# A change to a kernel

A Trainium2 kernel in Tile. Each change is traced through the code before it is run; then its result is given, and at the end why.

## The inputs

From the reference program:

~~~python
D_MODEL = 1024
BATCH = 1
SEQ = 256
DEPTH = 2
HEAD_DIM = 128
MOBA_HEADS = 4
RET_HEADS = 4
MOBA_BLOCK = 256
MOBA_TOPK = 3
MOBA_QCHUNK = 32
RET_CHUNK = 128
CONV_WIDTH = 3
PEER_HEADS = 8
PEER_NKEYS = 128
PEER_NEXPERTS = PEER_NKEYS * PEER_NKEYS
PEER_TOPK = 16
PEER_DKEY = 256
PEER_TOKCHUNK = 128
ROPE_THETA = 10000.0
EPS = 1e-6
N_EVEN = (DEPTH + 1) // 2
N_ODD = DEPTH // 2
MOBA_W = MOBA_HEADS * HEAD_DIM
RET_W = RET_HEADS * HEAD_DIM
EVEN_SPLITS = (MOBA_W, MOBA_W, MOBA_W, RET_W, RET_W, RET_W, RET_W)
EVEN_IN = sum(EVEN_SPLITS)
EVEN_OUT_IN = MOBA_W + RET_W
DEPTH_2 = 1
CHUNK = 64
N_PREV_CHUNKS = 8
BAND = (N_PREV_CHUNKS + 1) * CHUNK
HEAD_DIM_2 = 64
N_HEADS_ATTN = 8
N_HEADS_RWKV = 8
D_ATTN = N_HEADS_ATTN * HEAD_DIM_2
D_RWKV = N_HEADS_RWKV * HEAD_DIM_2
REL_CLIP = 128
DECAY_LORA = 64
AAA_LORA = 64
MV_LORA = 32
GATE_LORA = 160
N_GROUPS = 4
EXPERTS_PER_GROUP = 8
N_EXPERTS = N_GROUPS * EXPERTS_PER_GROUP
TOP_K_IN_GROUP = 2
D_EXPERT = 256
D_PLE = 256
def setup_inputs(seed=0):
    out = dict(first_inputs(seed))
    for name, value in second_inputs(seed + 1).items():
        if name != "x":
            out[name + "_2"] = value
    return out
def setup_inputs(seed=0):
    import zlib
    import numpy as np
    out = dict(_drawn_inputs(seed))
    spreads = {}
    factors = {'norm_ffn': 3.673,
     'rel_bias_2': 28.765,
     'decay_up_2': 8.0,
     'aaa_base_2': 8.0,
     'k_k_2': 193.057,
     'k_a_2': 8.0,
     'r_k_2': 3.427,
     'gn_g_2': 32.141,
     'gn_b_2': 92.158,
     'w_branch_attn_2': 2.705,
     'router_grp_bias_2': 21.163,
     'router_exp_bias_2': 22.397}
    for name, (base, spread) in spreads.items():
        noise = np.random.default_rng([zlib.crc32(name.encode()), seed]).standard_normal(out[name].shape)
        drawn = base * np.exp(spread * noise) if base else spread * noise
        out[name] = __import__('jax').numpy.asarray(drawn.astype(out[name].dtype))
    for name, factor in factors.items():
        out[name] = (out[name] * factor).astype(out[name].dtype)
    return out
~~~

## The kernel

This version passes the check below. Parts that the changes do not touch are left out, as marked.

~~~python
from contextlib import ExitStack, nullcontext
import numpy as np
import concourse.bass as bass
import concourse.tile as tile
from concourse import mybir
F32 = mybir.dt.float32
F32R = mybir.dt.float32r
I32 = mybir.dt.int32
U32 = mybir.dt.uint32
BF16 = mybir.dt.bfloat16
F16 = mybir.dt.float16
AF = mybir.ActivationFunctionType
ALU = mybir.AluOpType
AX = mybir.AxisListType
PSUM = bass.MemoryType.PSUM
P = 128
S = 256
D = 1024
DK = D // P
# ... lines 20 to 23 left out
ALPHA = 2.0 ** 0.25
# ... lines 25 to 28 left out
RECTS = ((0, 2, 16), (2, 2, 8), (4, 4, 4), (8, 8, 2))
NCAND = 80
GATE_UNIT = 2.0 ** 14
SQRT = (-0.49999831, 0.37499936, -0.3139437, 0.27433988)
NO_SYNC = mybir.DependencyInfo(mybir.DependencyClass.NoSync, mybir.DependencyReason.DATA)
PACE = 5
TAIL = 2
# ... lines 36 to 41 stand in the diff
    A = dict(A)
    A["exp_gu_g"] = A["exp_gu"].rearrange("(g e) q p c -> g e q p c", g=4)
    A["exp_down_g"] = A["exp_down"].rearrange("(g e) f p c -> g e f p c", g=4)
    ctx = ExitStack()
    V = nc.vector
    ACT = nc.scalar
    def pool(name, bufs=1, side=None):
        return tc.tile_pool(name=name, bufs=bufs, side=side, reuse_waits="tile")
    const = ctx.enter_context(pool("const", 1))
    rawp = ctx.enter_context(pool("rawp", 4))
    wp = ctx.enter_context(pool("wp", 2))
    hp = ctx.enter_context(pool("hp", 1))
    xp = ctx.enter_context(pool("xp", 1))
    tinyp = ctx.enter_context(pool("tinyp", 3))
    mm_ps = ctx.enter_context(tc.tile_pool(name="mm_ps", bufs=2, space=PSUM))
    sm_ps = ctx.enter_context(tc.tile_pool(name="sm_ps", bufs=4, space=PSUM))
    banks = [0]
    def mmt(nm, side=None):
        banks[0] += 1
        return mm_ps.tile([P, 512], F32, tag=f"mm{banks[0] % 2 if side is None else side}", name=nm)
# ... lines 62 to 67 left out
    h = hp.tile([P, 2, D], F32, tag="h", name="h")
    for t in range(2):
        nc.sync.dma_start(h[:, t, :], A["x"][t * P:(t + 1) * P, :])
    ident = cload("ident", [P, P])
    gains = cload("gains", [P, 4, DK])
    iota = cload("iota", [P, P])
    conv = cload("conv", [P, 3, DK])
# ... lines 75 to 80 stand in the diff
            loads[:] = [nc.sync.dma_start(raw, src)]
        hi = (pool or wp).tile([P, 1024], F32R, tag=tag + "hi", name=tag + "hi")
        lo = (pool or wp).tile([P, 1024], F32R, tag=tag + "lo", name=tag + "lo")
        i = split(raw, hi, lo)
        for x, y in zip(i, behind or ()):
            tc.add_manual_dep(x.ins, y.ins.name, NO_SYNC, reason="behind")
        return hi, lo
# ... lines 88 to 90 left out
    def mm(o, l, r, start, stop):
        i = nc.tensor.matmul(o, l, r, start=start, stop=stop)
        per, n = paced
        if per and n // per < len(marks):
            tc.add_manual_dep(i.ins, marks[n // per].name, NO_SYNC, reason="pace")
# ... lines 96 to 101 left out
    def acc_t(o, w, xT, base, nk, n=P):
# ... lines 103 to 107 left out
    def proj_t(o, src, xT, n=P):
        acc_t(o, wload(src), xT, 0, DK, n)
    def proj_n(os_, srcs, xT, width=512):
        n = len(srcs)
        per = 1024 // width
        for g in range(n):
            w = wload(srcs[g])
            for part in range(2):
                for j in range(per):
                    k = per * g + j
                    ws = w[part][:, j * width:(j + 1) * width]
                    for t in range(2):
                        ts = slice(t * P, (t + 1) * P)
                        last = part == 1 and k == n * per - 1
                        mm(os_[t], xT[0][:, k, ts], ws, part == 0 and k == 0, last)
                        if part == 0:
                            mm(os_[t], xT[1][:, k, ts], ws, False, False)
    def rsqrt(r, v):
        n = v.shape[-1]
        ti = tinyp.tile([P, n], I32, tag="rsi", name="rsi")
        y, z, w, w2, p, q = [tinyp.tile([P, n], F32, tag=f"rst{i}", name="rst") for i in range(6)]
        def times_plus(o, a, b, c):
            if n == 1:
                return V.scalar_tensor_tensor(o, a, b, c, op0=ALU.mult, op1=ALU.add)
            V.tensor_tensor(o, a, b, op=ALU.mult)
            return V.tensor_tensor(o, o, c, op=ALU.add)
        V.tensor_scalar(ti, v.bitcast(I32), 1, None, op0=ALU.arith_shift_right)
        V.tensor_scalar(y.bitcast(I32), ti, -1.0, 1597463007.0, op0=ALU.mult, op1=ALU.add)
        V.tensor_tensor(z, y, v, op=ALU.mult)
        if n == 1:
            V.tensor_scalar(w, z, y, -1.0, op0=ALU.mult, op1=ALU.add)
        else:
            V.tensor_tensor(w, z, y, op=ALU.mult)
            V.tensor_scalar(w, w, -1.0, None, op0=ALU.add)
        V.tensor_tensor(w2, w, w, op=ALU.mult)
        V.tensor_scalar(p, w, SQRT[3], SQRT[2], op0=ALU.mult, op1=ALU.add)
        V.tensor_scalar(q, w, SQRT[1], SQRT[0], op0=ALU.mult, op1=ALU.add)
        V.tensor_tensor(z, w, y, op=ALU.mult)
        times_plus(p, p, w2, q)
        return times_plus(r, p, z, y)
# ... lines 148 to 151 left out
    def to_T(src, n, emit, bank=None):
        for k in range(n):
            ps = (bank or smt)("tp")
            for t in range(2):
                nc.tensor.transpose(ps[:, t * P:(t + 1) * P], src(t, k), ident)
            emit(k, ps[:, :S])
    def to_T1(src, emit):
        for q in range(2):
            ps = smt("tp")
            for j in range(4):
# ... lines 162 to 167 stand in the diff
        return slice(t * P, (t + 1) * P)
    class Scratch:
        def __init__(self, pool, tag="nhalf", bufs=2):
            self.pool, self.tag, self.bufs, self.n = pool, tag, bufs, 0
        def half(self):
            return self.pool.tile([P, 512], F32, tag=self.tag, name="nhalf", bufs=self.bufs)
        def row(self, i):
            return self.pool.tile([P, D], F32, tag=f"nrow{i}", name="nrow")
    class Rms:
        def __init__(self, gi, room):
            self.gi, self.room = gi, room
            self.xT = xtiles()
            self.ss = tinyp.tile([P, 2, 2], F32, tag="ss", name="ss")
        def late(self):
            return self.xT
        def half(self, t, n):
            ACT.activation(self.room.half(), h[:, t, half(n)], AF.Square, accum_out=self.ss[:, t, n:n + 1])
            if n == 1:
                self.finish(t, self.rstd(t))
        def rstd(self, t):
# ... lines 188 to 191 left out
            rsqrt(r, v)
            return r
        def finish(self, t, r):
            xn = self.room.row(t)
            for n in range(2):
                V.tensor_scalar(xn[:, half(n)], h[:, t, half(n)], r, None, op0=ALU.mult)
            self.transposed(t, xn)
        def transposed(self, t, x):
            def emit(q, ps):
                for j in range(4):
# ... lines 202 to 204 left out
                    ACT.activation(o[0], ps[:, j, :], AF.Copy, scale=g)
                    V.scalar_tensor_tensor(o[1], ps[:, j, :], g, o[0], op0=ALU.mult, op1=ALU.subtract)
            to_T1(x, emit)
    class Unscaled(Rms):
        def __init__(self, gi, room):
            Rms.__init__(self, gi, room)
            self.r = []
        def half(self, t, n):
            if n == 0:
                self.transposed(t, h[:, t, :])
            Rms.half(self, t, n)
        def finish(self, t, r):
            self.r.append(r)
# ... lines 218 to 238 stand in the diff
            for i in range(2):
# ... lines 240 to 246 stand in the diff
                def emit(q, ps):
                    evacuated[:] = split(ps, *[a[:, 4 * q:4 * q + 4, tok(t)] for a in self.xT])
                to_T1(h[:, t, :], emit)
                if self.parts:
                    ACT.copy(self.parts[0][:, t, :], h[:, t, :])
                    if t == 1:
                        for i in range(2):
                            V.tensor_tensor(self.parts[1][:, i, :], h[:, i, :], self.parts[0][:, i, :], op=ALU.subtract)
    class Entry(Ln):
        def __init__(self, room):
            self.room = room
            self.fn, *gb = [room.row(i) for i in range(3)]
            for dst, name in ((self.fn, "final_norm"), (gb[0], "lnr00"), (gb[1], "lnr01")):
                nc.sync.dma_start(dst, A[name].partition_broadcast(P))
            Ln.__init__(self, [room.row(3 + i) for i in range(2)], gb)
            self.ss = tinyp.tile([P, 2, 2], F32, tag="ss", name="ss")
        def half(self, t, n):
            ACT.activation(self.room.half(), h[:, t, half(n)], AF.Square, accum_out=self.ss[:, t, n:n + 1])
            V.tensor_tensor(self.y[t][:, half(n)], h[:, t, half(n)], self.fn[:, half(n)], op=ALU.mult)
            Ln.half(self, t, n)
# ... lines 267 to 271 left out
        def late(self):
# ... lines 273 to 275 left out
    def make_entry(room):
        return None if stop == "peer1" else Entry(room)
    def fresh(make):
        with pool("fresh") as fp:
            nxt = make(Scratch(fp))
            for t in range(2):
# ... lines 282 to 288 stand in the diff
                for j in range(2):
                    k = 2 * g + j
                    ws = w[part][:, j * 512:(j + 1) * 512]
                    first = g == order[0] and j == 0 and part == 0
                    last = g == order[-1] and j == 1 and part == 1
                    mm(os_[t][n], xT[0][:, k, tok(t)], ws, first, last)
                    if part == 0:
                        mm(os_[t][n], xT[1][:, k, tok(t)], ws, False, False)
        for g in order[:both]:
            for n in range(2):
                w = wload(src[n, g])
                for t in range(2):
                    block(w, g, n, t)
        late = {}
        for t in range(2):
# ... lines 304 to 310 stand in the diff
        def f(t, n, ps):
            V.tensor_tensor(h[:, t, half(n)], h[:, t, half(n)], ps, op=ALU.add)
            nxt.half(t, n)
        return f
    def softmax_rows(pool, sc, n, scale, prob, tagp):
        mx = tinyp.tile([P, n], F32, tag=tagp + "mx", name=tagp + "mx")
        V.tensor_reduce(mx, sc, axis=AX.X, op=ALU.max)
        V.tensor_scalar(mx, mx, -scale, None, op0=ALU.mult)
        sm = tinyp.tile([P, n], F32, tag=tagp + "sm", name=tagp + "sm")
        for i in range(n):
            ACT.activation(prob[:, i, :], sc[:, i, :], AF.Exp, bias=mx[:, i:i + 1], scale=scale,
# ... lines 322 to 325 left out
    def even_mixer(xr, gi):
        xT, rs = xr
        with pool("evo") as wo, pool("evn") as np_, pool("evp") as ep, pool("evw", 2) as ew:
# ... lines 329 to 335 left out
            def project(c):
                os_ = [mmt(f"ev{c}") for _ in range(2)]
                proj_n(os_, [A["even_w_in"][c, g] for g in range(4)], xT)
                return os_
            def rotated(c, tag):
# ... lines 341 to 343 left out
                for t in range(2):
                    raw = ew.tile([P, 4, 2, 64], F32, tag="rraw", name="rraw")
                    ACT.activation(raw.rearrange("p h r d -> p (h r d)"), os_[t], AF.Copy, scale=rs[t])
# ... lines 347 to 350 left out
                    V.tensor_tensor(ro, raw, cosb, op=ALU.mult)
                    for r in range(2):
                        V.tensor_tensor(tmp[:, :, r, :], raw[:, :, 1 - r, :],
# ... lines 354 to 360 left out
            def plain(c, tag):
                os_ = project(c)
                v = ep.tile([P, 2, 512], F32, tag=tag, name=tag)
                for t in range(2):
                    ACT.activation(v[:, t, :], os_[t], AF.Copy, scale=rs[t])
# ... lines 366 to 388 left out
            scale = 128.0 ** -0.5
            softmax_rows(ep, sc0, 4, scale, sc0, "a")
            softmax_rows(ep, sc1, 4, scale, sc1, "b")
# ... lines 392 to 394 left out
            for t in range(2):
                ACT.activation(sg[:, t, :], og[t], AF.Silu, scale=rs[t])
            for t in range(2):
# ... lines 398 to 412 left out
                rsqrt(rr, ss)
# ... lines 414 to 418 left out
            def emit(k, ps):
                split(ps, cat[0][:, 4 + k, :], cat[1][:, 4 + k, :])
            to_T(lambda t, k: sg[:, t, k * P:(k + 1) * P], 4, emit)
            for hh in range(4):
# ... lines 423 to 431 left out
                split(po[:, :S], cat[0][:, hh, :], cat[1][:, hh, :])
            nxt = Rms(gi, Scratch(np_))
            out_proj(wo, A["even_w_out"], cat, add_to_h(nxt), (2, 3, 0, 1), 2)
            return nxt.xT
    def odd_mixer(xT, gi):
        with pool("odo") as wo, pool("odp") as ep, pool("odw", 2) as ew:
# ... lines 438 to 442 left out
            for c in range(DK):
# ... lines 444 to 456 left out
                split(y, cat[0][:, c, :], cat[1][:, c, :])
            nxt = Rms(gi, Scratch(ep))
            out_proj(wo, A["odd_w_out"], cat, add_to_h(nxt))
            return nxt.xT
    def peer(l, xT, make):
        with ExitStack() as es:
            hbp = es.enter_context(pool("hb"))
            pw = es.enter_context(pool("pw", 4))
            pip = es.enter_context(pool("pi"))
            last = hbp.tile([P, 32, S], F32, tag="last", name="H")
# ... lines 467 to 469 left out
            h0es = ExitStack()
            h0p = h0es.enter_context(pool("h0"))
            mid = h0p.tile([P, 32, S], F32, tag="mid", name="H")
            scratch = [x.rearrange("p a b -> p (a b)") for x in (mid, last)]
# ... lines 474 to 494 left out
            qTs = [sview([S]) for _ in range(2)]
# ... lines 496 to 500 left out
            sh = [sview([S], U32) for _ in range(4)]
            af, bf, st = sview([S]), sview([S]), sview([S])
# ... lines 503 to 533 left out
            def decode_b():
                q = PO.rearrange("p t h k -> p (t h k)")
                V.tensor_scalar(st, af, 8.0, 16.0, op0=ALU.mult, op1=ALU.add)
                V.scalar_tensor_tensor(st, af, 16.0, st, op0=ALU.mult, op1=ALU.min)
                V.tensor_scalar(bf, af, 4.0, 32.0, op0=ALU.mult, op1=ALU.add)
                V.tensor_tensor(st, st, bf, op=ALU.min)
                V.tensor_scalar(bf, af, 2.0, 48.0, op0=ALU.mult, op1=ALU.add)
                V.tensor_tensor(st, st, bf, op=ALU.min)
                flat = abb.rearrange("p r t h k -> p r (t h k)")
                V.tensor_tensor(flat[:, 1, :], q, st, op=ALU.subtract)
# ... lines 544 to 554 left out
            def lookup(t, r):
                def f():
# ... lines 557 to 560 left out
                    src = oh
                    for i, n in enumerate((8, 4, 2)):
                        V.tensor_tensor(red[i], src[:, :, 0:n, :], src[:, :, n:2 * n, :], op=ALU.add)
                        src = red[i]
                    V.tensor_tensor(res[:, r, t, :, :], src[:, :, 0, :], src[:, :, 1, :], op=ALU.add)
# ... lines 566 to 582 left out
            done = [0]
            credit = [0.0]
            def advance(limit, us):
                credit[0] = min(credit[0] + us, 4.0)
                while done[0] < min(limit, len(steps)) and credit[0] > 0:
                    cost, f = steps[done[0]]
                    f()
                    done[0] += 1
# ... lines 591 to 597 left out
            w = wload(A["peer_w_q"][l, 0])
            for c in range(16):
                pq = mmt("pq")
                acc_t(pq[:, :S], w, xT, 0, DK)
                w = wload(A["peer_w_q"][l, c + 1] if c < 15 else A["peer_u"][l, 0])
# ... lines 603 to 606 left out
            low = h0es.enter_context(pool("h1")).tile([P, 64, S], F32, tag="low", name="H")
            parts = (0, 64, low), (64, 96, mid), (96, NK, last)
# ... lines 609 to 620 left out
            def gates(grp, n):
# ... lines 622 to 628 left out
                for o, end, part in parts:
# ... lines 630 to 635 left out
                    if m < size:
                        ACT.activation(hv[:, :, m:], pv[:, :, o + m:end], AF.Copy, scale=1.0 / GATE_UNIT)
            grp, due = 0, 0.0
            for i1 in range(NK):
                ph = mmt("ph")
                acc_t(ph[:, :S], w, xT, 0, DK)
                if i1 < NK - 1:
                    w = wload(A["peer_u"][l, i1 + 1])
# ... lines 644 to 653 left out
                if done[0] < len(steps):
# ... lines 655 to 672 left out
            def value_block(i1, w, v, t, ns=(0, 1)):
                for i, (a, b) in enumerate(((0, 0), (1, 0), (0, 1))):
                    ws = w[a][:, i1 % 2, tok(t)]
                    for n in ns:
                        mm(acc[t][n], ws, v[b][:, half(n)], i1 == 0 and i == 0, i1 == NK - 1 and i == 2)
            tail, held = None, []
            for i1 in range(0, NK, 2):
                if i1 == 96:
                    h0es.close()
                    tail = es.enter_context(pool("tail"))
# ... lines 683 to 686 left out
                split(rows(i1, i1 + 2), *w)
                vs = [wload(A["peer_v"][l, i1 + j], *((tail, f"v{i1 + j}") if keep else ())) for j in range(2)]
# ... lines 689 to 694 left out
            for t in range(2):
                for n in range(2):
                    for i1, w, v in held:
                        value_block(i1, w, v, t, (n,))
                    V.tensor_tensor(h[:, t, half(n)], h[:, t, half(n)], acc[t][n], op=ALU.add)
                    if nxt:
                        nxt.half(t, n)
            return nxt.late() if nxt else None
    def top16(src, vals, idx, tmp):
        V.max(vals[:, 0:8], src)
        V.max_index(idx[:, 0:8], vals[:, 0:8], src)
        V.match_replace(tmp, vals[:, 0:8], src, NEG)
        V.max(vals[:, 8:16], tmp)
        V.max_index(idx[:, 8:16], vals[:, 8:16], tmp)
# ... lines 709 to 712 left out
    def residual(y, ln):
        def f(t, n, ps):
            V.scalar_tensor_tensor(y[t][:, half(n)], h[:, t, half(n)], ALPHA, ps, op0=ALU.mult, op1=ALU.add)
            ln.half(t, n)
        return f
    def brows(pool, i):
        return [brow(pool, f"lnr{i}{j}", f"gb{j}") for j in range(2)]
    def band_mixer(xT):
        with ExitStack() as es:
            op = es.enter_context(pool("bout"))
            acc = op.tile([P, DK, S], F32, tag="acc", name="acc")
            sg = op.tile([P, DK, S], F32, tag="sg", name="sg")
            yT, pre = rwkv_and_band(xT, op, acc, sg)
            ep = es.enter_context(pool("mixp"))
            wo = es.enter_context(pool("mixo"))
            mixT = [ep.tile([P, DK, S], F32R, tag=f"mx{i}", name=f"mx{i}") for i in range(2)]
            gb = brows(ep, 1)
            for c in range(DK):
                if c % 2 == 0:
                    w = wload(A["w_branch"][1, c // 2])
# ... lines 733 to 736 left out
                split(acc[:, c, :], mixT[0][:, c, :], mixT[1][:, c, :])
            y = [ep.tile([P, D], F32, tag=f"ym{t}", name="ym") for t in range(2)]
            ln = Ln(y, gb)
            ln.parts = parts_of_h(pre[0])
            out_proj(wo, A["w_out"], mixT, residual(y, ln))
            return ln.xT, pre, ln.parts
    def rwkv_and_band(xT, op, acc, sg):
        with ExitStack() as es:
            ep = es.enter_context(pool("bp"))
            oT = [ep.tile([P, 4, S], F32R, tag=f"oT{i}", name=f"oT{i}") for i in range(2)]
            es2 = ExitStack()
            early = es2.enter_context(pool("early"))
            ew = es2.enter_context(pool("bw", 2))
# ... lines 750 to 764 left out
            M = ep.tile([P, 2, 8, 4, P], F32, tag="M", name="M")
            nc.gpsimd.memset(M, 0.0)
            def columns(c, dst, ew, after=None):
# ... lines 768 to 773 left out
                own = ew.tile([P, S], F32, tag="shd", name="shd")
                ACT.activation(own[:n], ps[:n, :S], AF.Copy, scale=rw1[:n, c:c + 1])
                with tc.issue_after(after.ins) if after else nullcontext():
                    V.scalar_tensor_tensor(dst, cs[:n, :S], rw[:n, c:c + 1], own[:n], op0=ALU.mult, op1=ALU.add)
# ... lines 778 to 793 left out
            def decays(c):
# ... lines 795 to 805 left out
                for t in range(2):
# ... lines 807 to 809 left out
                    ACT.activation(e[:, 2, :], pv[:, t, 0, :], AF.Exp, bias=mid[:, t, 0:1], scale=-1.0)
            ps = smt("kn")
            for c in range(4):
                columns(4 + c, kT[:, c, :], ew)
                sq = ew.tile([P, S], F32, tag="kksq", name="kksq")
                ACT.activation(sq, kT[:, c, :], AF.Square, scale=cv[:, 1, c:c + 1])
# ... lines 816 to 823 left out
            normed = rsqrt(rr, nr)
# ... lines 825 to 842 left out
            for c in range(4):
                t1 = ew.tile([P, S], F32, tag="kadj", name="kadj")
                ACT.activation(t1, aT[:, c, :], AF.Identity, scale=cv[:, 2, c:c + 1], bias=ka1[:, c:c + 1])
# ... lines 846 to 855 left out
            es2.close()
            lp = es.enter_context(pool("late"))
            lw = es.enter_context(pool("latew", 2))
            masks = load("rw_masks", [P, 8, P], lp)
            tmask = load("tmask", [P, 2, P], lp)
            X, XT = {}, {}
# ... lines 862 to 887 left out
            def invert():
                for lev in range(2, 8):
                    for t in range(2):
                        for g in range(2):
                            x, xt = X[t, g], XT[t, g]
                            ps = smt("i1")
                            for i in range(4):
                                last = mm(ps[:, i * P:(i + 1) * P], M[:, t, 2 * i + g, 0, :], x[:, i, :], True, True)
                            marks.append(last.ins)
# ... lines 897 to 900 left out
                            for i in range(4):
                                last = mm(ps2[:, i * P:(i + 1) * P], t1[:, i, :], xt[:, i, :], True, True)
                            if lev < 7:
                                ps3 = smt("i3")
                                for i in range(4):
                                    last = mm(ps3[:, i * P:(i + 1) * P], xt[:, i, :], t1[:, i, :], True, True)
                                V.tensor_tensor(x, x, ps3.rearrange("p (a b) -> p a b", a=4), op=ALU.add)
                            marks.append(last.ins)
# ... lines 909 to 912 left out
            def values():
                with pool("vg") as vp, pool("vgw", 2) as vw:
# ... lines 915 to 927 left out
                    for i, src in enumerate((BT, KT)):
                        ps = smt("bkt")
                        for c in range(4):
                            nc.tensor.transpose(ps[:, c * P:(c + 1) * P], src[:, c, 0:P], ident)
# ... lines 932 to 944 left out
            def chunk(t):
                pr_ = smt("rhs")
                for hh in range(8):
# ... lines 948 to 950 left out
                    last = mm(pr_[:, hh * 64:(hh + 1) * 64], M[:, t, hh, 2, :], vn[:, t, hh * 64:(hh + 1) * 64],
                       t == 0, t == 0 or odd == 1)
                marks.extend([last.ins] * REST)
# ... lines 954 to 956 left out
                for hh in range(8):
                    sl = slice(hh * 64, (hh + 1) * 64)
                    last = mm(ps[:, sl], XT[t, hh % 2][:, hh // 2, :], rhs[:, sl], True, True)
                marks.extend([last.ins] * REST)
                sa = lw.tile([P, 512], F32, tag="rc", name="sa")
                ACT.copy(sa, ps)
                if t == 0:
                    ps = smt("s1")
                    for c in range(4):
                        sl = slice(c * P, (c + 1) * P)
                        mm(ps[:, sl], bkn[:, 0, sl], sa[:, sl], True, False)
                        last = mm(ps[:, sl], bkn[:, 1, sl], vn[:, 0, sl], False, True)
                    marks.extend([last.ins] * REST)
# ... lines 970 to 976 left out
                for hh in range(8):
# ... lines 978 to 982 left out
                    last = mm(py[:, sl], M[:, t, hh, 1, :], sa[:, sl], False, t == 0 or odd == 1)
                marks.extend([last.ins] * REST)
# ... lines 985 to 996 left out
                rsqrt(rr, vr)
                V.tensor_tensor(y3, y3, rr[:, :, None].to_broadcast([P, 8, 64]), op=ALU.mult)
            values()
            es3 = ExitStack()
            attend = band_attention(xT, oT, es3.enter_context(pool("batt")), es3.enter_context(pool("battw", 2)))
# ... lines 1002 to 1005 left out
            def emit(k, ps):
                t1 = lw.tile([P, S], F32, tag="it1", name="yt")
                ACT.activation(t1, ps, AF.Identity, scale=cv[:, 4, k:k + 1], bias=cv[:, 5, k:k + 1])
                V.tensor_tensor(t1, t1, bonus[:, k, :], op=ALU.add)
                V.tensor_tensor(t1, t1, gT[:, k, :], op=ALU.mult)
                split(t1, yT[0][:, k, :], yT[1][:, k, :])
            to_T(lambda t, k: yn[0][:, t, k * P:(k + 1) * P], 4, emit)
            attend()
            es3.close()
# ... lines 1015 to 1025 left out
            for c in range(DK):
                if c == GATES:
                    for k in range(0, DK, 2):
                        w = wload(A["w_branch"][0, k // 2])
# ... lines 1030 to 1033 left out
            pre = prepare()
            return yT, pre
    def band_attention(xT, oT, ep, ew):
# ... lines 1037 to 1041 left out
        os_ = [mmt("bv") for _ in range(2)]
# ... lines 1043 to 1046 left out
        def core():
            for side in range(2):
                b = 64 * side
                probs = []
                for t in range(2):
                    n = P * (t + 1)
                    sc = ep.tile([P, 4, n], F32, tag=f"bsc{t}", name=f"bsc{t}")
                    nc.sync.dma_start(sc, A[f"bias{t}"][:, side])
# ... lines 1055 to 1066 left out
                for c in range(4):
                    ps = mmt("bpt", 1)
                    for i, src in enumerate((probs[0][:, c, :], probs[1][:, c, 0:P], probs[1][:, c, P:])):
                        nc.tensor.transpose(ps[:, i * P:(i + 1) * P], src, ident)
# ... lines 1071 to 1075 left out
                    split(po[b:b + 64, :S], oT[0][b:b + 64, c, :], oT[1][b:b + 64, c, :])
        return core
    def prepare():
        es = ExitStack()
        cp = es.enter_context(pool("carry", side="right"))
        rs = cp.tile([P, DK, 2, 36], F32R, tag="rs", name="rs")
        raw = rawp.tile([P, 1024], F32, tag="raw", name="raw")[:, :DK * 36].rearrange("p (k c) -> p k c", k=DK)
        nc.sync.dma_start(raw, A["router"])
        split(raw, rs[:, :, 0, :], rs[:, :, 1, :])
# ... lines 1085 to 1089 left out
        V.tensor_scalar(iota1, iota, 1.0, None, op0=ALU.add)
        return es, (rs, rb, iota1), ple_products(cp)
    def parts_of_h(es):
        xp_ = es.enter_context(pool("parts", side="right"))
        return [xp_.tile([P, 2, D], F32R, tag=f"xn{i}", name=f"xn{i}") for i in range(2)]
    def moe(x):
        xT, (carry, (rs, rb, iota1), products), xn = x
        pp = ctx.enter_context(pool("pp")).tile([P, 2, D], F32, tag="pp", name="pp")
        with ExitStack() as es:
            ep = es.enter_context(pool("mp", 1))
            ew = es.enter_context(pool("mw", 2))
            ws_ = es.enter_context(pool("mws", 2))
            def st(shape, name, dt=F32, tag=None):
                return ep.tile(shape, dt, tag=tag or name, name=name)
            last_load = loads[0].ins if loads else None
            order = st([P, 2, P], "order")
            nc.sync.dma_start(order, A["order"])
            g8 = st([P, 2, 8], "g8")
            V.memset(g8, NEG)
            lg = st([P, 2, 36], "lg")
            m8, i8 = st([P, 2, 8], "m8"), st([P, 2, 8], "i8", U32)
            goh, key = st([P, 2, 4], "goh"), st([P, 2, 4], "key")
            sel = st([P, 2, 4, P], "sel", F32R)
            ps, pr = smt("rt"), smt("rank")
            idle = st([P, 1], "idle")
            for n in range(2):
                products(pp, n)
            with tc.issue_after(evacuated[0].ins):
                ACT.activation(idle, g8[:, 0, 0:1], AF.Exp)
            lT = st([P, S], "lT")
# ... lines 1120 to 1126 left out
            for t in range(2):
# ... lines 1128 to 1135 left out
                if t == 1:
                    mm(place, order[:, 1, :], goh[:, 0, :], True, False)
                mm(place, order[:, 0, :], goh[:, t, :], t == 0, True)
# ... lines 1139 to 1141 left out
            xc = [st([P, DK, 4, P], f"xc{i}", F32R) for i in range(2)]
            for k in range(DK):
                for i in range(2):
                    ps = mmt("xc")
                    for t in range(2):
                        gathered = mm(ps, xn[i][:, t, k * P:(k + 1) * P], sel[:, t, :, :].rearrange("p g s -> p (g s)"), t == 0, t == 1)
# ... lines 1148 to 1152 left out
            with tc.issue_after(grouped.ins):
                ge, gs = st([P, 2, 4], "ge"), st([P, 2], "gs_")
# ... lines 1155 to 1158 left out
                pick, best = st([P, 2, 8, 4], "pick"), st([P, 2, 8], "best")
# ... lines 1160 to 1162 left out
                n8, j8 = st([P, 2, 8], "n8"), st([P, 2, 8], "j8", U32)
# ... lines 1164 to 1166 left out
                wk = st([P, 2, 2], "wk")
# ... lines 1168 to 1172 left out
                V.tensor_tensor(wk[:, :, 1], wk[:, :, 0], wk[:, :, 1], op=ALU.mult)
                cc, comb = st([P, 2, 2, 8], "cc"), st([P, 2, 8], "comb")
                V.tensor_tensor(cc, iota[:, None, None, 0:8].to_broadcast([P, 2, 2, 8]),
                                j8[:, :, 0:2][:, :, :, None].to_broadcast([P, 2, 2, 8]), op=ALU.is_equal)
                ACT.activation(idle, wk[:, 0, 1:2], AF.Silu)
                V.tensor_tensor(cc, cc, wk[:, :, :, None].to_broadcast([P, 2, 2, 8]), op=ALU.mult)
                V.tensor_tensor(comb, cc[:, :, 0, :], cc[:, :, 1, :], op=ALU.add)
            carry.close()
            late = es.enter_context(pool("late"))
            y = late.tile([P, 2, D], F32, tag="y2", name="y2")
            wr = es.enter_context(pool("mwr", RAWS))
            turn = [0]
            rooms = [(0, rawp, "raw")] * 4
            rooms += [(48 * (j // 2 + 1) - 12, ep, f"yc{j % 2}{j // 2}") for j in range(8)]
            rooms += [(0, wr, "raw")] * RAWS
            def stream(src):
                i = turn[0]
                turn[0] += 1
                while True:
                    end, where, tag = room = rooms.pop(0)
                    if tag == "raw" or i < end:
                        break
                rooms.append(room)
                return wload(src, *((ws_, "m") if i % 4 >= 2 else (None, "w")), where, tag, last_load if i < 32 else None,
                             evacuated if i < EARLY else (evacuated[0], chosen) if i < 4 else None)
            def up(src, xs):
                pu = smt("gu")
                for q in range(4):
                    w = stream(src(q))
                    for part in range(2):
                        for j in range(2):
                            k = 2 * q + j
                            ws = w[part][:, j * 512:(j + 1) * 512]
                            mm(pu, xs[0][k], ws, k == 0 and part == 0, k == 7 and part == 1)
                            if part == 0:
                                mm(pu, xs[1][k], ws, False, False)
                return pu
            def middle(pu, wcol):
                hs = ew.tile([P, S], F32, tag="hs", name="hs")
                ACT.activation(hs, pu[:, 0:S], AF.Silu)
                V.scalar_tensor_tensor(hs, pu[:, S:], wcol, hs, op0=ALU.mult, op1=ALU.mult)
# ... lines 1214 to 1217 left out
                hl = ew.tile([P, S], F32R, tag="hl", name="hl")
                split(pt[:, :S], hh, hl)
                return hh, hl
            def down(src, hT, acc, first, last):
                for f in range(2):
                    w = stream(src(f))
                    for i, (a, v) in enumerate(((0, 0), (1, 0), (0, 1))):
# ... lines 1225 to 1231 stand in the diff
                down(lambda f: A["exp_down"][8 * g + e, f], hT, accs[g], e == 0, e == 7)
                if e == 7:
                    yc[g] = [st([P, D], f"yc{i}{g}", F32R) for i in range(2)]
                    for n in range(2):
                        split(accs[g][n], *[a[:, half(n)] for a in yc[g]])
            def overflow():
                kb, ko = st([P, 2, 4], "kb"), st([P, 2], "ko")
# ... lines 1239 to 1241 left out
                both = st([P, 4, P], "so", F32R, "sel")
                so = both[:, 0:2, :]
                V.tensor_tensor(so, iota[:, None, :].to_broadcast([P, 2, P]),
                                ko[:, :, None].to_broadcast([P, 2, P]), op=ALU.is_equal)
                xo2 = late.tile([P, 2, DK, P], F32R, tag="xo", name="xo")
# ... lines 1247 to 1250 left out
                co = st([P, 8], "co")
                V.tensor_copy(co, pw_[:, 0:8])
                soT = both[:, 2:4, :].rearrange("p t s -> p (t s)")
                ps = smt("soT")
                for t in range(2):
                    nc.tensor.transpose(ps[:, t * P:(t + 1) * P], so[:, t, :].bitcast(F32), ident)
                V.tensor_copy(soT, ps[:, :S])
                for k in range(DK):
                    ps = smt("xo")
                    for t in range(2):
                        mm(ps[:, :P], h[:, t, k * P:(k + 1) * P], so[:, t, :].bitcast(F32), t == 0, t == 1)
# ... lines 1262 to 1271 stand in the diff
                for n in range(2):
                    sl = slice(n * 512, (n + 1) * 512)
                    split(acc[n], yo[0][:, sl], yo[1][:, sl])
                for t in range(2):
                    for n in range(2):
                        sl = slice(n * 512, (n + 1) * 512)
                        ps = mmt("so")
                        for i in range(2):
                            mm(ps, soT[:, t * P:(t + 1) * P], yo[i][:, sl], i == 0, i == 1)
                        V.scalar_tensor_tensor(h[:, t, sl], ps, 1.0 / ALPHA, h[:, t, sl], op0=ALU.mult, op1=ALU.add)
            cw, selT = st([P, 4, 8], "cw"), st([P, 4, S], "selT", F32R)
            flag, big = st([P, 2], "flag", I32), st([P, 4], "big")
            def weights():
# ... lines 1285 to 1295 left out
                for t in range(2):
                    mm(pc[:, 0:4], order[:, 1, :], goh[:, t, :], t == 0, t == 1)
                cnt = st([P, 8], "cnt")
                V.memset(cnt, -1.0)
                V.tensor_copy(cnt[:, 0:4], pc[:, 0:4])
                V.tensor_scalar(big, cnt[:, 0:4], float(P), None, op0=ALU.is_gt)
                c8, ci = st([P, 8], "c8"), st([P, 8], "ci", U32)
                V.max(c8, cnt)
# ... lines 1304 to 1312 stand in the diff
                            weights()
                    else:
# ... lines 1315 to 1338 stand in the diff
        pT = ep.tile([P, 2, 2, S], F32R, tag="pT", name="pT_")
        parts = [pT[:, i, :, :] for i in range(2)]
        split(raw, *parts)
        ws = [wload(A["ple_proj"][n, 0], ep, f"pp{n}") for n in range(2)]
        def products(pp, n):
            os_ = [mmt("pp") for _ in range(2)]
            for t in range(2):
                for k in range(2):
                    for i, (a, b) in enumerate(((0, 0), (1, 0), (0, 1))):
                        mm(os_[t], parts[a][:, k, tok(t)], ws[n][b][:, half(k)], k == 0 and i == 0, k == 1 and i == 2)
# ... lines 1349 to 1355 stand in the diff
            ln = Ln(y, gb, True)
            def sink(t, n, ps):
                sg = ew.tile([P, 512], F32, tag="psg", name="psg")
                ACT.activation(sg, ps, AF.Sigmoid)
# ... lines 1360 to 1366 stand in the diff
                 lambda x: peer(1, x, make_entry), lambda x: x, band_mixer, moe, ple)
        for n, f in list(zip(names[1:], parts))[names.index(name):]:
            x = f(x)
            if stop == n:
                break
    makes = {"in": lambda room: Unscaled(0, room), "mix0": rms(1), "peer0": rms(2), "mix1": rms(3), "peer1": make_entry}
    origin = start or "in"
    if origin in makes:
        after(origin, fresh(makes[origin]))
    else:
        xT = xtiles()
        to_T(lambda t, k: h[:, t, k * P:(k + 1) * P], DK, lambda k, ps: split(ps, xT[0][:, k, :], xT[1][:, k, :]))
        if origin != "ln0":
            pre = prepare()
            if origin == "ln2":
                pp = ctx.enter_context(pool("pp")).tile([P, 2, D], F32, tag="pp", name="pp")
                for n in range(2):
                    pre[2](pp, n)
                pre[0].close()
            else:
# ... lines 1387 to 1393 stand in the diff
            nc.sync.dma_start(out[t * P:(t + 1) * P, :], h[:, t, :])
    ctx.close()
def gran_t(w, c0, n):
    w = w[:, c0:c0 + n * P].reshape(DK, P, n, P)
    return w.transpose(2, 1, 0, 3).reshape(n, P, 1024)
def gran_n(w, c0, n):
# ... lines 1400 to 1402 left out
def constants():
# ... lines 1404 to 1406 left out
    half = 64
    inv = np.float32(10000.0) ** (-np.arange(half, dtype=np.float32) / np.float32(half))
# ... lines 1409 to 1431 left out
    up = (q[:, None] < q[None, :]).astype(np.float32)
    inc = (q[:, None] <= q[None, :]).astype(np.float32)
    c["order"] = np.stack([up, np.ones((P, P), np.float32)], 1)
    c["tmask"] = np.stack([up, inc], 1)
    c["rdec"] = dec.transpose(1, 0, 2)
    return {k: np.ascontiguousarray(v, dtype=np.float32) for k, v in c.items()}
def arrange(inp):
# ... lines 1439 to 1482 left out
    a["ple_gate"] = gran_n(f["ple_gate_2"][0], 0, 2)
# ... lines 1484 to 1495 left out
    arrays, A = {}, {}
    for name, a in arrange(inputs).items():
        arrays[f"in_{name}"] = a
        A[name] = nc.dram_tensor(f"in_{name}", a.shape, mybir.dt.from_np(a.dtype), kind="ExternalInput").ap()
# ... lines 1500 to 1504 left out
~~~

## The check

Each version is built for the chip and then run in the instruction-level simulator with its race detector on. The run must end, and the outputs must be finite and agree with the reference within bounds. A version can fail by a data race, a semaphore race, a deadlock, NaN or inf, wrong values, a read of memory that it has not written, or a refusal by the build. The simulator fills memory that was never written with NaN and refuses most reads of bytes that still belong to an earlier tile. Tile gives a tile its slot at its first write; tiles of one tag take their slots in the order in which the code first writes them, while other ready work may be reordered; a deadlock over slots is found when the kernel is built.

## Change 1, to the kernel above

~~~diff
--- before.py
+++ after.py
@@ -36,6 +36,7 @@
 EARLY = 2
 GATES = 0
 REST = 2
+AHEAD = 4
 RAWS = 5
 def program(tc, A, out, stop=None, start=None):
     nc = tc.nc
@@ -75,6 +76,14 @@
     def split(src, hi, lo):
         return ACT.copy(hi, src), V.tensor_tensor(lo, src, hi, op=ALU.subtract)
     loads = []
+    def rload(src):
+        raw = rawp.tile([P, 1024], F32, tag="raw", name="raw")
+        loads[:] = [nc.sync.dma_start(raw, src)]
+        return raw
+    def wsplit(raw, pool, tag):
+        w = tuple(pool.tile([P, 1024], F32R, tag=tag + x, name=tag + x) for x in ("hi", "lo"))
+        split(raw, *w)
+        return w
     def wload(src, pool=None, tag="w", raws=None, rawtag="raw", after=None, behind=None):
         raw = (raws or rawp).tile([P, 1024], F32, tag=rawtag, name="raw")
         with tc.issue_after(after) if after else nullcontext():
@@ -162,6 +171,8 @@
                 k = 4 * q + j
                 nc.tensor.transpose(ps[:, j * P:(j + 1) * P], src[:, k * P:(k + 1) * P], ident)
             emit(q, ps.rearrange("p (k t) -> p k t", k=4))
+    def behind(i):
+        return tc.issue_after(i.ins) if i is not None else nullcontext()
     def half(n):
         return slice(n * 512, (n + 1) * 512)
     def tok(t):
@@ -218,21 +229,23 @@
         def late(self):
             return self.xT, self.r
     class Ln:
-        def __init__(self, y, gb, final=False):
-            self.y, self.gb = y, gb
+        def __init__(self, y, gb, final=False, in_turn=False):
+            self.y, self.gb, self.in_turn, self.done = y, gb, in_turn, None
             self.xT = None if final else xtiles()
             self.parts = None
             self.st = tinyp.tile([P, 2, 2, 6], F32, tag="lst", name="lst")
         def half(self, t, n):
-            V.bn_stats(self.st[:, t, n, :], self.y[t][:, half(n)])
+            with behind(self.done):
+                V.bn_stats(self.st[:, t, n, :], self.y[t][:, half(n)])
             if n == 1:
                 mv = tinyp.tile([P, 2], F32, tag="lmv", name="lmv")
                 V.bn_aggr(mv, self.st[:, t, :, :])
                 v = tinyp.tile([P, 1], F32, tag="lv", name="lv")
                 self.variance(t, v, mv[:, 1:2])
                 r = tinyp.tile([P, 1], F32, tag="lr", name="lr")
-                rsqrt(r, v)
-                self.finish(t, mv[:, 0:1], r)
+                scale = rsqrt(r, v)
+                with behind(scale if self.in_turn else None):
+                    self.finish(t, mv[:, 0:1], r)
         def variance(self, t, v, var):
             V.tensor_scalar(v, var, 1e-5, None, op0=ALU.add)
         def finish(self, t, m, r):
@@ -240,7 +253,9 @@
                 y, g, b = [a[:, half(i)] for a in (self.y[t], *self.gb)]
                 V.scalar_tensor_tensor(y, y, m, g, op0=ALU.subtract, op1=ALU.mult)
                 x = h[:, t, half(i)] if self.xT else y
-                V.scalar_tensor_tensor(x, y, r, b, op0=ALU.mult, op1=ALU.add)
+                last = V.scalar_tensor_tensor(x, y, r, b, op0=ALU.mult, op1=ALU.add)
+                if self.in_turn and t == 0:
+                    self.done = last
                 if not self.xT:
                     nc.sync.dma_start(out[t * P:(t + 1) * P, half(i)], y)
             if self.xT:
@@ -282,7 +297,7 @@
                 for n in range(2):
                     nxt.half(t, n)
             return nxt.late()
-    def out_proj(wpool, src, xT, sink, order=(0, 1, 2, 3), both=1):
+    def out_proj(wpool, src, xT, sink, order=(0, 1, 2, 3), both=1, ready=()):
         os_ = [[mmt(f"o{t}{n}") for n in range(2)] for t in range(2)]
         def block(w, g, n, t):
             for part in range(2):
@@ -304,7 +319,8 @@
             for n in range(2):
                 for g in order[both:]:
                     if t == 0:
-                        late[n, g] = wload(src[n, g], wpool, f"o{n}{g}")
+                        w = ready[n, g] if (n, g) in ready else rload(src[n, g])
+                        late[n, g] = w if isinstance(w, tuple) else wsplit(w, wpool, f"o{n}{g}")
                     block(late[n, g], g, n, t)
                 sink(t, n, os_[t][n])
     def add_to_h(nxt):
@@ -1225,7 +1241,7 @@
                         for n in range(2):
                             mm(acc[n], hT[a][:, f * P:(f + 1) * P], w[v][:, n * 512:(n + 1) * 512],
                                first and f == 0 and i == 0, last and f == 1 and i == 2)
-            yc, accs = {}, {}
+            yc, accs, nonlocal_group = {}, {}, []
             def finish_expert(e, g, hT):
                 if e == 0:
                     accs[g] = [mmt(f"ea{n}") for n in range(2)]
@@ -1262,10 +1278,10 @@
                     split(ps[:, :P], xo[0][:, k, :], xo[1][:, k, :])
                 acc = [mmt(f"eo{n}") for n in range(2)]
                 for e in range(8):
-                    pu = up(lambda q: A["exp_gu_g"][bass.ds(group, 1), e, q].rearrange("a p c -> (a p) c"),
+                    pu = up(lambda q: A["exp_gu_g"][bass.ds(nonlocal_group[0], 1), e, q].rearrange("a p c -> (a p) c"),
                             [[x[:, k, :] for k in range(DK)] for x in xo])
                     hT = middle(pu, co[:, e:e + 1])
-                    down(lambda f: A["exp_down_g"][bass.ds(group, 1), e, f].rearrange("a p c -> (a p) c"),
+                    down(lambda f: A["exp_down_g"][bass.ds(nonlocal_group[0], 1), e, f].rearrange("a p c -> (a p) c"),
                          hT, acc, e == 0, e == 7)
                 yo2 = late.tile([P, 2, D], F32R, tag="xo", name="yo")
                 yo = [yo2[:, i, :] for i in range(2)]
@@ -1304,9 +1320,13 @@
                 V.max_index(ci, c8, cnt)
                 V.tensor_copy(flag[:, 0:1], c8[:, 0:1])
                 V.tensor_copy(flag[:, 1:2], ci[:, 0:1])
-            before = None
+            before, vals = None, []
             for g in range(4):
                 for e in range(8):
+                    if (g, e) == (3, 0):
+                        vals += [nc.values_load(flag[0:1, 0:1], min_val=0, max_val=256),
+                                 nc.values_load(flag[0:1, 1:2], min_val=0, max_val=3)]
+                        nonlocal_group[:] = vals[1:]
                     pu = up(lambda q: A["exp_gu"][8 * g + e, q], [[x[:, k, g, :] for k in range(DK)] for x in xc])
                     if before is None:
                         with tc.issue_after(gathered.ins):
@@ -1315,24 +1335,23 @@
                         finish_expert(*before)
                     before = (e, g, middle(pu, cw[:, g, e:e + 1]))
             finish_expert(*before)
-            vals = nc.values_load(flag[0:1, 0:1], min_val=0, max_val=256), \
-                nc.values_load(flag[0:1, 1:2], min_val=0, max_val=3)
-            group = vals[1]
+            ahead = {(0, g): wload(A["ple_gate"][0, g]) if g < 2 else rload(A["ple_gate"][0, g]) for g in range(AHEAD)}
             with tc.If(vals[0] > P):
                 overflow()
             gb_ = st([P, 2, D], "gb", tag="xc0")
             for i in range(2):
                 nc.sync.dma_start(gb_[:, i, :], A[f"lnr2{i}"].partition_broadcast(P))
-            ln = Ln([y[:, t, :] for t in range(2)], [gb_[:, i, :] for i in range(2)])
+            ln = Ln([y[:, t, :] for t in range(2)], [gb_[:, i, :] for i in range(2)], in_turn=True)
             for t in range(2):
                 for n in range(2):
                     ps = mmt("sc")
                     for g in range(4):
                         for i in range(2):
                             mm(ps, selT[:, g, t * P:(t + 1) * P], yc[g][i][:, half(n)], g == 0 and i == 0, g == 3 and i == 1)
-                    V.scalar_tensor_tensor(y[:, t, half(n)], h[:, t, half(n)], ALPHA, ps, op0=ALU.mult, op1=ALU.add)
+                    with behind(ln.done):
+                        V.scalar_tensor_tensor(y[:, t, half(n)], h[:, t, half(n)], ALPHA, ps, op0=ALU.mult, op1=ALU.add)
                     ln.half(t, n)
-            return ln.xT, pp
+            return ln.xT, pp, ahead
     def ple_products(ep):
         raw = rawp.tile([P, 1024], F32, tag="raw", name="raw")[:, :512].rearrange("p (k t) -> p k t", k=2)
         nc.sync.dma_start(raw, A["p"])
@@ -1349,7 +1368,7 @@
                 ACT.copy(pp[:, t, half(n)], os_[t])
         return products
     def ple(x):
-        xT, pp = x
+        xT, pp, ahead = x
         with pool("pl") as ep, pool("plo") as wo, pool("plw", 2) as ew:
             gb = brows(ep, 3)
             y = [ep.tile([P, D], F32, tag=f"y{t}", name="y3") for t in range(2)]
@@ -1360,7 +1379,7 @@
                 V.tensor_tensor(sg, pp[:, t, half(n)], sg, op=ALU.mult)
                 V.scalar_tensor_tensor(y[t][:, half(n)], h[:, t, half(n)], ALPHA, sg, op0=ALU.mult, op1=ALU.add)
                 ln.half(t, n)
-            out_proj(wo, A["ple_gate"], xT, sink, both=0)
+            out_proj(wo, A["ple_gate"], xT, sink, both=0, ready=ahead)
     def after(name, x):
         names = ("in", "mix0", "peer0", "mix1", "peer1", "ln0", "ln1", "ln2", "out")
         parts = (lambda x: even_mixer(x, 1), lambda x: peer(0, x, rms(2)), lambda x: odd_mixer(x, 3),
@@ -1387,7 +1406,7 @@
                 xn = parts_of_h(pre[0])
                 for t in range(2):
                     evacuated[:] = split(h[:, t, :], *[a[:, t, :] for a in xn])
-            xT = (xT, pre, xn) if origin == "ln1" else (xT, pp)
+            xT = (xT, pre, xn) if origin == "ln1" else (xT, pp, {})
         after(origin, xT)
     if stop not in (None, "out"):
         for t in range(2):
~~~

### Trace

1. The hunks in order.
 - `AHEAD = 4`, a constant.
 - `rload` (a `rawp` "raw" tile plus a DMA) and `wsplit` (two F32R tiles, then `split`).
 - `behind(i)`, an issue-order context.
 - `Ln`: `in_turn` and `done`; `bn_stats` and `finish` wrapped in `behind`; `last` recorded in `finish`.
 - `out_proj`: a `ready` argument; the late weights use `rload` and `wsplit`, or ready tiles.
 - `nonlocal_group`, a list, replaces `group` in the two `overflow` lambdas.
 - `values_load` moves to (g, e) = (3, 0).
 - `ahead` is built before `tc.If`: g 0 and 1 by `wload` (`rawp` "raw", `wp` "whi"/"wlo"), g 2 and 3 by `rload` (`rawp` only).
 - `moe` uses `in_turn=True` and `behind(ln.done)`, and returns `ahead`; `ple` unpacks it; the restart path passes `{}`.

2. `rload` and `wsplit`. Does the late path keep its bytes? Formerly `wload(src[n, g], wpool, f"o{n}{g}")` made a raw tile, a DMA, and tiles tagged `o{n}{g}hi/lo`. Now `wsplit(rload(src), wpool, f"o{n}{g}")` gives the same tags and the same [P, 1024] shapes. ScalarE writes hi, and VectorE writes lo from raw and hi. Both work on SBUF, which is legal for them. The default `ready=()` makes `(n, g) in ready` false, so the other mixers take the `rload` branch. This closes with equal tiles in equal order.

3. `behind` in `Ln`. Could the new edges form a cycle? `rsqrt` with n == 1 returns the `scalar_tensor_tensor` from `times_plus`, which has `.ins`. For t = 0, `done` is None, so `behind` is a null context. `finish(0)` is queued behind `scale`, which its operand r needs anyway. For t = 1 the y writes and `bn_stats` wait behind `last` of t = 0, i = 1. That instruction needs `h[:, 0]`, y[0] and r, and nothing of t = 1. All these edges point backwards in program order on VectorE. `wload` has a parameter also named `behind`, but it uses it only as a list. No cycle arises here.

4. `values_load`. Who writes `flag` before the first read? `weights()` is called where `before is None`, at (0, 0), and ends in `V.tensor_copy(flag[:, 0:1], ...)` and `flag[:, 1:2]`. The load is traced at (3, 0), 24 experts later. `nonlocal_group[:] = vals[1:]` holds one value before `overflow()` is traced, so `nonlocal_group[0]` exists, bounded 0 to 3. `vals[0] > P` still guards the block. The name closes on the line `vals += [...]`.

5. `ahead`, values. Keys are (0, 0) to (0, 3), each from `A["ple_gate"][0, g]`, the same source that `out_proj` would read as `src[0, g]`. For g 0 and 1 the entry is a tuple, used directly; for g 2 and 3 a raw tile goes through `wsplit(w, wpool, "o02")` and "o03". With `both=0`, `order[0:]` visits g 0 to 3. All values are right if the tiles live that long.

6. `ahead`, the raw slots. `rawp` has 4 slots under "raw". The loads of g 0 and 1 release theirs after `split`; the loads of g 2 and 3 are held until `wsplit` in `ple`. So two of the four remain usable by whatever comes between, if slots are taken from a free pool. This alone leaves room.

7. `ahead`, the split slots. `wp = ctx.enter_context(pool("wp", 2))`, so tags "whi" and "wlo" have two slots each. `wload(A["ple_gate"][0, 0])` has `pool=None, tag="w"`: first writes take one whi and one wlo. The call for g = 1 takes the second of each, once the last expert's tiles are released. Their only later readers are `block(late[n, g], g, n, t)` in `ple`: `mm(os_[t][n], xT[0]..., ws, ...)` for t = 0, and again for t = 1, because `late` is reused. So both whi slots and both wlo slots stay taken until `ple`.

8. Does anything between ask for "whi"? `with tc.If(vals[0] > P): overflow()` is next in the code. Its body is traced whatever the runtime value. For e = 0, `up` calls `stream(src(q))`. The count by hand: each expert makes 4 streams in `up` and 2 in `down`; 32 experts make 192. So `turn[0]` is 192 after `finish_expert(*before)`, and the first overflow stream has i = 192 and 192 % 4 = 0. The expression `((ws_, "m") if i % 4 >= 2 else (None, "w"))` gives (None, "w"), hence `wp` "whi" and "wlo". i = 193 asks again; 194 and 195 use `ws_`; 196 uses `wp` again. Over 8 experts there are 48 streams, 24 of them in `wp`. Before the change the last `wp` tiles were those of expert 31, released by its own matmuls, so nothing held a slot across the block.

9. Could the slot of g = 0 be freed first? Its release waits for `ple`'s matmuls with `xT` for t = 0 and t = 1. That `xT` is `ln.xT`, made by transposing `h` after `finish`, which needs `y`, written from `V.scalar_tensor_tensor(y[:, t, half(n)], h[:, t, half(n)], ALPHA, ps, ...)`. `overflow` writes the same `h[:, t, sl]` before it, so these reads must follow the block. The block cannot be split either: its content is scheduled as one unit. Thus `overflow`'s first hi tile needs a slot that only `ple` frees, and `ple` needs `overflow` finished.

10. Could order or another slot break the cycle? Tiles of one tag are first written in code order, so g = 0 and g = 1 take their slots before i = 192 does. A third slot under "whi" does not exist, and `ws_` is a different pool. A runtime count below 128 does not help, since slots are assigned at build. The restart path's `{}` is not used in the full run, where `start` is None. Left-out lines include other parts of `overflow`, but the printed `up` and `down` calls there decide this.

11. `ple` and the return. `xT, pp, ahead = x` matches `return ln.xT, pp, ahead` and `(xT, pp, {})`. No fault in unpacking.

12. Weighing. Values, names, issue edges and the moved register loads close. The `wp` cycle does not: two slots, two holders that live past the `If`, and a third claimant inside it. It is met on every schedule and found when slots are assigned. The forecast is a deadlock over the "whi"/"wlo" slots at build.

Verdict before the run: it deadlocks (chance of passing: 5 in 100).

### Result

The version deadlocked.

~~~text
DeadlockException: Deadlock detected!
Tile whi_26874 (needed by I-26811, BassTileConditionalBlock from kernel.py::1339) is waiting for a slot of tag 'whi' (without tag= or offset=, a tile's tag is its name) of pool 'wp' (bufs=2); all of that tag's slots are held by whi_26797, whi_26803.
If the tiles on a line above must be live at the same time, raise bufs= for their tag or give some of them another tag.
  line 1520, in kernel: with tile.TileContext(nc, schedule_with_timeline_sim=True) as tc:
~~~

## Trying a fix

Steps 7 to 10 already found this fault. `whi_26797` and `whi_26803` are the g = 0 and g = 1 holders of step 7, and `whi_26874`, needed by block I-26811, is step 8's claimant at i = 192. A repair must give the block's streams slots that `ple` does not hold; `ws_` has two.

~~~diff
--- before.py
+++ after.py
@@ -1210,5 +1210,5 @@
                         break
                 rooms.append(room)
-                return wload(src, *((ws_, "m") if i % 4 >= 2 else (None, "w")), where, tag, last_load if i < 32 else None,
+                return wload(src, *((ws_, "m") if i % 4 >= 2 or i >= 192 else (None, "w")), where, tag, last_load if i < 32 else None,
                              evacuated if i < EARLY else (evacuated[0], chosen) if i < 4 else None)
             def up(src, xs):
~~~

The 192 expert streams keep their pools, and all 48 streams of `overflow` take `mhi` and `mlo`, whose two slots are released by matmuls before or inside the block. No tile or byte is added. Raw tiles of g = 2 and 3 leave two `rawp` slots for the block. The remaining risk is a left-out claimant of `wp`, or a fault in the moved register loads or issue edges that the deadlock hid. Chance of passing: 82 in 100.

The patched version deadlocked.

~~~text
DeadlockException: Deadlock detected!
Tile raw_26896 (needed by I-26811, BassTileConditionalBlock from kernel.py::1339) is waiting for a slot of tag 'raw' (without tag= or offset=, a tile's tag is its name) of pool 'rawp' (bufs=4); only 2 of that tag's slots are held (by raw_26807, raw_26809), but this control-flow block can't start until as many are free as its body uses.
If the tiles on a line above must be live at the same time, raise bufs= for their tag or give some of them another tag.
  line 1520, in kernel: with tile.TileContext(nc, schedule_with_timeline_sim=True) as tc:
~~~

### A second try, on top of the first

The first fault is gone, and another one that it hid now shows: no `whi` slot is named, and the same block I-26811 lacks tag `raw` of `rawp`. Step 6 held that two free slots leave room. The message refutes that for a block: it cannot start until as many are free as its body uses. `raw_26807` and `raw_26809` are the `rload` tiles of g = 2 and 3, held until `wsplit` in `ple`. The list `rooms` hands `overflow` the four `rawp` entries and the `RAWS` = 5 entries of `wr` in turn, so its 48 streams use all four slots, while two are free. `ple` follows the block, so nothing frees the others. This repair keeps `rawp` out of the block: its entries end at stream 192, and the five of `wr`, held by nothing past the experts, serve it.

~~~diff
--- before.py
+++ after.py
@@ -1199,5 +1199,5 @@
             wr = es.enter_context(pool("mwr", RAWS))
             turn = [0]
-            rooms = [(0, rawp, "raw")] * 4
+            rooms = [(192, rawp, "raw")] * 4
             rooms += [(48 * (j // 2 + 1) - 12, ep, f"yc{j % 2}{j // 2}") for j in range(8)]
             rooms += [(0, wr, "raw")] * RAWS
@@ -1207,5 +1207,5 @@
                 while True:
                     end, where, tag = room = rooms.pop(0)
-                    if tag == "raw" or i < end:
+                    if where is wr or i < end:
                         break
                 rooms.append(room)
~~~

For i below 192 the choice of room is unchanged, since every `rawp` entry still qualifies. From 192 on, `rawp` entries are popped and not put back, and five `wr` entries remain, so the loop always ends. The printed body then asks for no slot of `rawp` or `wp`; `mwr` and `mws` are free before it. No bytes are added. A left-out user of either held pool in `overflow`, or a later fault in the change, is the remaining risk. Chance of passing: 86 in 100.

The patched version passed the check.

The run confirms both slot repairs for the build and the simulator; the patched version was not run on a chip. The patch cures the fault and keeps all four preloads. The block gives up its share of `wp` and `rawp`: it rotates over two `ws_` pairs and five `wr` slots. The tiles that the experts leave in the two `ws_` slots, of streams 190 and 191, must be released before the block starts; only tiles taken inside the block are released inside it. No run tested the second patch without the first.

## Why change 1 failed

The language rules decide the first deadlock: tiles of one tag share `bufs` slots, and an `If` block is scheduled as a discrete unit. The second message adds the rule for the other: where, as here, the body uses none of the tiles that hold a tag's slots, a control-flow block starts only when as many slots of that tag are free as its body uses, so two free slots are not enough for a body that uses all four. Before the change, the matmuls of the experts released the `wp` tiles and `split` released the `rawp` tiles ahead of the block, and nothing that `ple` reads held a slot of either pool across it.

On a chip. The build stops while the instructions are being ordered, so no program exists and nothing reaches a chip.

The trace in hindsight. The forecast was right and reached by a right cause. Steps 7 and 8 decided it, and step 9 supplies the other half, `ple` waiting for the block.

One detail of steps 7 and 8 is false. The loop calls `up` for an expert before `finish_expert(*before)` for the one before it, so the last `wp` tiles before the preloads, of streams 188 and 189, are the `down` weights of expert 30. Expert 31's `up` takes streams 184 to 187 and its `down` takes 190 and 191, which use `ws_`. Those `wp` tiles are still released by the matmuls that read them, so the verdict stands.

Step 6 is wrong in its conclusion: two free `rawp` slots do not leave room for a block whose body uses four. The first deadlock hid this, and the first try repeated it. The patched version passed once the printed streams of the block used neither `wp` nor `rawp`. The messages do not name "wlo", whose tiles the same calls take and release.

To carry over. When a tile is taken before a control-flow block and has a reader after it, count for each tag so held, the raw tiles included, the free slots against those that the block's body uses. For a tag of which the body's own tiles hold no slot yet, as here, at least as many slots as the body uses must be free before the block starts, whether or not its body will run.
